# A change to a kernel

A Trainium2 kernel in raw Bass. Each change is traced through the code before it is run; then its result is given, and at the end why.

## The inputs

From the reference program:

~~~python
D_MODEL = 1024
BATCH = 1
SEQ = 2048
DEPTH = 2
DEC_BATCH = 1
DEC_SEQ = 64
PAST_LEN = 2048
CHUNK = 64
HEAD_DIM = 64
QBLK = 128
BRANCH_W = D_MODEL // 2
H_A = BRANCH_W // HEAD_DIM
A_BACK_CHUNKS = 8
A_WINDOW = A_BACK_CHUNKS * CHUNK
A_REL_CLIP = 128
H_B = BRANCH_W // HEAD_DIM
FORGET_BIAS_INIT = 4.0
H_C = BRANCH_W // HEAD_DIM
KV_C = max(1, H_C // 4)
C_WINDOW = 128
C_BACK_CHUNKS = C_WINDOW // CHUNK
H_D = BRANCH_W // HEAD_DIM
H_IDX = 4
D_IDX = 64
TOPK_MAX = 256
NUM_BUCKETS = 32
T5_MAX_DISTANCE = 128
NORM_EPS = 1e-6
NEG_INF = -1e30
N_AB = DEPTH - DEPTH // 2
N_CD = DEPTH // 2
D_A = H_A * HEAD_DIM
D_B = H_B * HEAD_DIM
D_C = H_C * HEAD_DIM
D_D = H_D * HEAD_DIM
D_MIX = D_A + D_B
AB_SIZES = (D_A, D_A, D_A, D_A, D_B, D_B, D_B, D_B, H_B)
CD_SIZES = (D_C, KV_C * HEAD_DIM, KV_C * HEAD_DIM, D_C, D_D, HEAD_DIM, HEAD_DIM, H_IDX * D_IDX, D_IDX, H_IDX, D_D)
P_AB = sum(AB_SIZES)
P_CD = sum(CD_SIZES)
kernel_name = 'hybrid_chunk_stream_encoder_step'
~~~

The reference program's inputs, by name, type and shape:

~~~text
x_prompt: float32 [1, 2048, 1024]
x_sample: float32 [1, 64, 1024]
cache_a_k: float32 [1, 1, 512, 8, 64]
cache_a_v: float32 [1, 1, 512, 8, 64]
cache_b_k: float32 [1, 1, 2048, 8, 64]
cache_b_v: float32 [1, 1, 2048, 8, 64]
cache_b_logf: float32 [1, 1, 2048, 8]
cache_c_k: float32 [1, 1, 128, 2, 64]
cache_c_v: float32 [1, 1, 128, 2, 64]
cache_d_k: float32 [1, 1, 2048, 64]
cache_d_v: float32 [1, 1, 2048, 64]
cache_d_idx: float32 [1, 1, 2048, 64]
norm_g: float32 [2, 1024]
w_in_ab: float32 [1, 1024, 4104]
b_forget: float32 [1, 8]
a_rel_table: float32 [1, 257, 8]
w_out_ab: float32 [1, 1024, 1024]
w_in_cd: float32 [1, 1024, 2756]
sinks_c: float32 [1, 8]
w_out_cd: float32 [1, 1024, 1024]
t5_table: float32 [32, 16]
final_g: float32 [1024]
~~~

## The kernel

This version passes the check below. Parts that the changes do not touch are left out, as marked.

~~~python
import numpy as np
import concourse.bass as bass
from concourse import mybir
from contextlib import ExitStack
F32 = mybir.dt.float32
BF16 = mybir.dt.bfloat16
F32R = mybir.dt.float32r
I32 = mybir.dt.int32
ALU = mybir.AluOpType
ACT = mybir.ActivationFunctionType
AX = mybir.AxisListType
P = 128
D = 1024
KT = D // P
SEQ = 2048
NB = SEQ // P + 1
LAST = NB - 1
ROWS = NB * P
HD = 64
PAIR = 2 * HD
HALF = D // 2
BANK = 512
CHUNK_TILES = BANK // P
TOPK = 256
NIDX = 4
RC = -(-ROWS // BANK)
TUNITS = HALF // P * RC
# ... lines 28 to 33 left out
FIRST_SEL = 2
# ... lines 35 to 38 left out
    def __init__(self, uses, slots):
        self.slots = slots
        self.per_pass = [len(range(s, uses, slots)) for s in range(slots)]
# ... lines 42 to 47 left out
def rows_of(ap):
    return ap.rearrange("(b p) c -> p b c", p=P)
class Ctx:
    pass
def allocate(nc, stack, prefix):
    sems = []
    def give_back():
        nc.clear_and_free_semaphores(sems)
        nc.all_engine_barrier()
    stack.callback(give_back)
    def sb(name, shape, dt=F32):
        return stack.enter_context(nc.sbuf_tensor(f"{prefix}_{name}", shape, dt))
    def ps(name, shape=(P, BANK), dt=F32):
        return stack.enter_context(nc.psum_tensor(f"{prefix}_{name}", list(shape), dt))
    def sem(name):
        sems.append(nc.alloc_semaphore(f"{prefix}_{name}"))
        return sems[-1]
    return sb, ps, sem
class BiasTiles:
    def __init__(self, nc, d, sb, ps, sem):
        self.nc, self.d = nc, d
        H = self.H = 8
        LA, LT = 768, 384
        self.lengths = (LA, LT)
        self.rev = sb("rev", [H, 257])
        self.t5 = sb("t5", [2 * H, 32])
        self.line_a = sb("line_a", [H, LA])
        self.line_t = sb("line_t", [2 * H, LT])
        self.line_d = sb("line_d", [2 * H, LT])
        self.flip = sb("flip", [P, P])
        self.widths = widths = [5 * P, 2 * P, 2 * P]
        self.tile = [sb(f"tile{k}", [P, H, w]) for k, w in enumerate(widths)]
        self.mask = sb("mask", [P, 5 * P])
        self.bank = [ps(f"bank{k}") for k in range(4)]
        self.loaded, self.lines, self.rel, self.stored, self.flipped, self.kept, self.out = (sem(n) for n in (
            "b_loaded", "b_lines", "b_relative", "b_stored", "b_flipped", "b_kept", "b_out"))
        self.backs = [sem(f"b_back_in{k}") for k in range(3)]
        self.pieces = [(k, h, c, min(w, c + BANK)) for k, w in enumerate(widths) for h in range(H)
                       for c in range(0, w, BANK)]
        self.ends = [max(n for n, x in enumerate(self.pieces) if x[0] == k) + 1 for k in range(3)]
# ... lines 88 to 106 left out
        for k, dst in enumerate((d.bias_a, d.bias_c, d.bias_d)):
# ... lines 108 to 125 left out
        for lo, hi, bucket in self.d.t5_runs:
# ... lines 127 to 133 left out
        dst, src = self.tile[k][:, h, c0:c1], self.bank[n % 4][:, 0:c1 - c0]
# ... lines 135 to 142 left out
def first_norm(nc, d, h_hi, h_lo):
    with ExitStack() as st:
        sb, ps, sem = allocate(nc, st, "norm1")
# ... lines 146 to 148 left out
        tiles = BiasTiles(nc, d, sb, ps, sem)
# ... lines 150 to 155 left out
        ident = sb("ident", [P, P])
        pT = [ps(f"pT{k}") for k in range(4)]
        consts, squared, varied, rooted, scaled, fixed, turned, kept, rounded, split = (sem(n) for n in (
            "consts", "squared", "varied", "rooted", "scaled", "fixed", "turned", "kept", "rounded", "split"))
        xin = [sem(f"xin{k}") for k in range(NX)]
        G = KT // CHUNK_TILES
# ... lines 162 to 257 left out
    units = [(j, n, c, r) for j, (kind, _) in enumerate(groups) for n, (c, r) in enumerate(group_units(kind))]
    NU = len(units)
# ... lines 260 to 313 left out
def project_semaphores(sem, banks=2):
# ... lines 315 to 317 left out
def project_ab(nc, d, h_hi, h_lo):
    GW = BANK // 2
    PASSES, GROUPS = 2, 4 * HALF // GW
    with ExitStack() as st:
        sb, ps, sem = allocate(nc, st, "ab")
        raw = sb("W_raw", [P, KT, GW])
# ... lines 324 to 335 left out
        small, fmm, fz, chain, exped, lned, gated, fsum, fst, wf_split = (sem(n) for n in (
            "small", "f_products", "f_logits", "f_chain", "f_exp", "f_ln", "f_gates", "f_sums", "f_stored", "wf_split"))
        raw_in, rounded, split, mm, passed_sp, passed_dve = (sem(n) for n in (
            "raw_in", "w_rounded", "w_split", "products", "passed_sp", "passed_dve"))
# ... lines 340 to 343 left out
        chunks = [(c, min(BANK, ROWS - c)) for c in range(0, ROWS, BANK)]
        units = []
# ... lines 346 to 348 left out
        NU = len(units)
# ... lines 350 to 352 left out
        def dest(i, j, n):
            kind, half = j // 2, j % 2
# ... lines 355 to 399 left out
        with nc.Block() as block:
            @block.sync
            def _(sp):
# ... lines 403 to 405 left out
                def load(at, i, j):
# ... lines 407 to 409 left out
                    src = d.w_ab[bass.ds(i * GROUPS + j, 1)].rearrange("g (k p) c -> p (g k) c", p=P)
# ... lines 411 to 440 left out
            def _(pe):
# ... lines 442 to 449 left out
                with pe.Fori(0, PASSES) as i:
                    for u, (j, n, c, r) in enumerate(units):
# ... lines 452 to 455 left out
                        if j < GROUPS // 2:
                            w = min(BANK, ROWS - r * BANK)
                            cols, rows = slice(c * P, (c + 1) * P), slice(r * BANK, r * BANK + w)
# ... lines 459 to 479 left out
            def _(dve):
# ... lines 481 to 483 left out
                nc.vector.tensor_tensor(wf_lo[:], wf[:], wf_hi[:].bitcast(F32), ALU.subtract).then_inc(wf_split, 1)
# ... lines 485 to 488 left out
                dve.wait_ge(fz, len(chunks))
                nc.vector.scalar_tensor_tensor(az[:], z[:], -1.0, z[:], ALU.mult, ALU.max).then_inc(chain, 1)
                dve.wait_ge(lned, 1)
                nc.vector.scalar_tensor_tensor(z[:], z[:], 0.0, az[:], ALU.min, ALU.subtract).then_inc(gated, 1)
                dve.wait_ge(gated, 1)
                nc.vector.tensor_copy(seq_s[:, SEQ:ROWS], z[:, SEQ:ROWS]).then_inc(chain, 1)
                nc.vector.tensor_tensor_scan(az[:], zero[:].broadcast_to([8, ROWS]), z[:], 0.0,
                                             ALU.add, ALU.subtract).then_inc(fsum, 1)
                dve.wait_ge(chain, 2)
                nc.vector.tensor_tensor_scan(seq_s[:], zero[:].broadcast_to([8, ROWS]), seq_s[:], 0.0,
                                             ALU.add, ALU.subtract).then_inc(fsum, 1)
                evacuate(dve, (1,), False, lambda eng, i, j: None if isinstance(i, int) else split_group(eng, i, j))
HEADS = 8
GROUP = BANK // P
# ... lines 503 to 514 stand in the diff
                self.units.append((h, blocks))
                begin = len(self.maxima)
                for i, b in enumerate(blocks):
                    start = max(0, b - BAND) if kind == "A" and b < LAST else 0
                    tiles = b + 1 - start if b < LAST else n_cache + 1
# ... lines 520 to 534 left out
                for t, i0, wide in pieces:
                    if wide > room:
                        self.chunks.append((u, []))
                        room = GROUP
                    self.chunks[-1][1].append((t, i0, wide, GROUP - room))
# ... lines 540 to 549 stand in the diff
        self.max_at = [[] for _ in range(NT)]
        self.rows_at = [[] for _ in range(NT)]
        for u in range(len(self.early), len(self.units)):
            begin = max(due[u - 1], 0)
            steps = due[u] - begin
            mine = list(self.max_of[u])
            for s in range(steps):
# ... lines 557 to 569 stand in the diff
                order.append(("row", u - 1))
        order.append(("row", self.early[-1]))
        for c in range(NT):
            order += self.max_at[c] + [("row", u) for u in self.rows_at[c]]
            order += [("bias", h, x) for h in self.bias_at[c] for x in range(2)]
        self.use = {x: n for n, x in enumerate(order)}
# ... lines 576 to 585 stand in the diff
        return [(at, len(o), self.find(o)) for o, at in runs]
    @staticmethod
    def find(wanted):
        for x in range(len(BIAS_ORDER) - len(wanted) + 1):
# ... lines 590 to 624 stand in the diff
        mx = [sb(f"mx{k}", [P, GROUP, 8]) for k in pair]
        nm = [sb(f"nm{k}", [P, GROUP, 1]) for k in pair]
        shift = [sb(f"shift{k}", [P, GROUP, FORGET], F32R) for k in pair]
# ... lines 628 to 631 left out
        p_t = [ps(f"p_t{k}") for k in range(3)]
# ... lines 633 to 635 left out
        forget_in = [sem(f"forget_in{k}") for k in pair]
        v_in = [sem(f"v_in{k}") for k in pair]
        (consts, fixed, ident_kept, rounded, copied, q_split, k_split, scored, s_free, negated, shifted, t_done, exped, valued, o_kept,
         turned, inverted, o_out, o_stored) = (sem(n) for n in (
            "consts", "fixed", "ident_kept", "rounded", "q_copied", "q_split", "k_split", "scored", "s_free", "negated", "shifted", "t_done",
            "exped", "valued", "o_kept", "turned", "inverted", "o_out", "o_stored"))
# ... lines 642 to 652 stand in the diff
                sp.wait_ge(k_split, 2 * h + 1)
            elif n == 1 and h:
                sp.wait_ge(k_split, 2 * h)
            elif h:
                sp.wait_ge(q_split, h)
# ... lines 658 to 676 stand in the diff
            if h >= 2:
                sp.wait_ge(s_free, plan.max_of[plan.units_of[h - 2][-1]][-1] + 1)
                sp.wait_ge(bias_turned, 2 * (h - 1))
            sp.dma_start(bias[j][:], d.bias_a[h]).then_inc(bias_in[j], 16)
        def value_loads(pool, h):
            j = h % 2
            if h >= 2:
                pool.wait_ge(valued, plan.last_of_head[h - 2] + 1)
# ... lines 685 to 705 stand in the diff
                                           q_a[j][HD:P, :].bitcast(F32), ALU.mult, ALU.subtract).then_inc(q_split, 1)
# ... lines 707 to 715 stand in the diff
                if isinstance(last, int):
                    pe.wait_ge(s_free, last + 1)
                elif last[0] == "row":
                    pe.wait_ge(row_kept, last[1] + 1)
                else:
                    pe.wait_ge(bias_kept, 2 * last[1] + last[2] + 1)
        with nc.Block() as block:
# ... lines 723 to 750 stand in the diff
                        while at < len(BIAS_ORDER):
                            n = 1
                            while at + n < len(BIAS_ORDER) and BIAS_ORDER[at + n] == BIAS_ORDER[at] + n:
                                n += 1
                            first = BIAS_ORDER[at]
                            done = nc.gpsimd.tensor_copy(bias_t[j][:, at * P:(at + n) * P], bias_t[j][:, first * P:(first + n) * P])
                            at += n
# ... lines 758 to 765 stand in the diff
                def maximum(m):
                    u, i, _, a, n = plan.maxima[m]
                    h, blocks = plan.units[u]
                    j, b, g = h % 2, blocks[i], plan.use[m]
# ... lines 770 to 790 stand in the diff
                        done = nc.tensor.matmul(out, q_b[j][:, rows], lo[:, ks], start=False,
                                                stop=(x + 1 == len(parts) and not diagonal))
                    if diagonal:
                        done = nc.tensor.matmul(p_s[g % 2][:, (n - 1) * P:n * P], identb[:], tri[:], start=False, stop=True)
                    done.then_inc(scored, 1)
                def shift_row(u):
                    blocks, g = plan.units[u][1], plan.use["row", u]
# ... lines 798 to 803 left out
                def turn_bias(h):
                    j = h % 2
                    pe.wait_ge(bias_in[j], 16 * (h // 2 + 1))
                    for x, offsets in enumerate((range(0, 4), range(4, 5))):
                        g = plan.use["bias", h, x]
                        bank_free(pe, g)
                        for n, o in enumerate(offsets):
                            done = nc.tensor.transpose(p_s[g % 2][:, n * P:(n + 1) * P],
                                                       bias[j][:, (BAND - o) * P:(BAND - o + 1) * P], ident[:])
                        done.then_inc(bias_turned, 1)
                def scores(c):
                    u, pieces = plan.chunks[c]
                    h, blocks = plan.units[u]
                    j = h % 2
# ... lines 818 to 829 stand in the diff
                        if diagonal:
                            done = nc.tensor.matmul(p_t[c % 3][:, at * P:(at + 1) * P], identb[:], tri_t[:],
                                                    start=False, stop=x + 1 == len(pieces))
                    done.then_inc(t_done, 1)
                def values(c):
                    u, pieces = plan.chunks[c]
                    h, blocks = plan.units[u]
                    j = h % 2
                    if c == plan.chunks_of[u][0] and u >= 2:
                        pe.wait_ge(o_kept, u - 1)
                    if c == plan.first_of_head[h]:
                        pe.wait_ge(v_in[j], 16 * 3 * (h // 2 + 1))
                    pe.wait_ge(exped, c + 1)
                    for x, (t, i0, n, at) in enumerate(pieces):
# ... lines 844 to 850 stand in the diff
                    done.then_inc(valued, 1)
                def turn(u):
                    pe.wait_ge(o_kept, u + 1)
                    if u >= 1:
                        pe.wait_ge(o_out, u)
                    for i in range(len(plan.units[u][1])):
                        done = nc.tensor.transpose(p_x[:, i * P:i * P + VW], o_t[u % 2][:, i * P:(i + 1) * P], ident[0:VW, 0:VW])
# ... lines 858 to 866 stand in the diff
                    if n:
                        shift_row(u - 1)
# ... lines 869 to 883 left out
                for u in plan.turn_at[NT] + plan.turn_at[NT + 1]:
                    turn(u)
            @block.scalar
# ... lines 887 to 896 stand in the diff
                    g = plan.use["row", u]
                    w = len(blocks) * P
                    act.wait_ge(row_turned, u + 1)
                    nc.scalar.activation(q_b[h % 2][SHIFT:FORGET, blocks[0] * P:blocks[0] * P + w],
                                         p_s[g % 2][SHIFT:FORGET, 0:w], ACT.Copy).then_inc(row_kept, 1)
                def keep(u):
                    w = len(plan.units[u][1]) * P
                    act.wait_ge(valued, plan.chunks_of[u][-1] + 1)
                    if u >= 2:
                        act.wait_ge(turned, u - 1)
                    nc.scalar.activation(o_t[u % 2][:, 0:w], p_o[u % 2][0:VW, 0:w], ACT.Copy).then_inc(o_kept, 1)
                act.wait_ge(fixed, FIXED)
# ... lines 909 to 922 left out
            def _(dve):
                def reduce(m):
                    u, i, nth, a, n = plan.maxima[m]
# ... lines 926 to 935 stand in the diff
                            dve.wait_ge(s_free, m - 1)
                        if m == plan.max_of[plan.units_of[h][0]][0]:
# ... lines 938 to 941 left out
                def negate(u):
                    n = len(plan.units[u][1])
                    nths = plan.maxima[plan.max_of[u][-1]][2] + 1
                    hi, lo = (shift[u % 2][:, 0:n, SHIFT + x:SHIFT + x + 1] for x in range(2))
# ... lines 946 to 951 left out
                    nc.vector.tensor_copy(hi, nm[u % 2][:, 0:n, :]).then_inc(negated, 1)
                    dve.wait_ge(negated, 2 * u + 2)
                    nc.vector.tensor_tensor(lo, nm[u % 2][:, 0:n, :], hi.bitcast(F32), ALU.subtract).then_inc(shifted, 1)
                def keep_bias(h):
                    j = h % 2
                    for x, w in enumerate((BANK, P)):
                        g = plan.use["bias", h, x]
                        if h >= 2:
                            dve.wait_ge(bias_laid, h - 1)
                        dve.wait_ge(bias_turned, 2 * h + x + 1)
                        nc.vector.tensor_copy(bias_t[j][:, x * BANK:x * BANK + w], p_s[g % 2][:, 0:w]).then_inc(bias_kept, 1)
                def add_bias(c):
                    h = plan.units[plan.chunks[c][0]][0]
                    if c == plan.first_of_head[h]:
                        dve.wait_ge(bias_laid, h + 1)
                    if c >= NST:
                        dve.wait_ge(exped, c - NST + 1)
                    dve.wait_ge(t_done, c + 1)
                    for at, n, x in plan.bias_runs(c):
                        done = nc.vector.tensor_tensor(s_t[c % NST][:, at * P:(at + n) * P], p_t[c % 3][:, at * P:(at + n) * P],
                                                       bias_t[h % 2][:, x * P:(x + n) * P], ALU.add)
                    done.then_inc(t_biased, 1)
                def output(u):
                    h, blocks = plan.units[u]
                    n, p = len(blocks), h // 2
                    view = p_x[:].rearrange("p (i c) -> p i c", c=P)
# ... lines 978 to 984 stand in the diff
                                            ).then_inc(o_out, 1)
                for j in pair:
                    nc.vector.memset(k_b[j][HD:AUX, :].bitcast(F32), 1.0).then_inc(fixed, 1)
                    nc.vector.memset(c_b[j][HD:AUX, :].bitcast(F32), 1.0).then_inc(fixed, 1)
                    nc.vector.memset(q_b[j][HD:AUX, :].bitcast(F32), 1.0).then_inc(fixed, 1)
                    nc.vector.memset(v[j][:, :, HD:VW], 1.0).then_inc(fixed, 1)
                    nc.vector.memset(v_c[j][:, :, HD:VW], 1.0).then_inc(fixed, 1)
# ... lines 992 to 1013 stand in the diff
                        if m == plan.max_of[plan.maxima[m][0]][-1]:
                            negate(plan.maxima[m][0])
                    for h in plan.bias_at[c]:
# ... lines 1017 to 1023 left out
class BlockPlan:
    def __init__(self, kind, n_cache):
        self.n_cache = n_cache
        self.units = [(b, x) for b in range(NB) for x in range(2)]
        self.parts, self.parts_of = [], []
        self.fills, self.fills_of = [], []
        self.chunks, self.chunks_of = [], []
# ... lines 1031 to 1052 left out
        self.tiles = [b + 1 if b < LAST else n_cache + 1 for b in range(NB)]
        NT = len(self.chunks)
        AHEAD = 5
# ... lines 1056 to 1079 left out
        order = [("mask", b, k) for b in self.early_blocks for k in turns(b)]
# ... lines 1081 to 1089 left out
        self.order = order
        self.masks_before = [sum(len(turns(x)) for x in range(b)) for b in range(NB + 1)]
        self.last_part = [self.fills[f][1][-1] for f in range(len(self.fills))]
def attention_by_blocks(nc, d, kind, q_first, key_srcs, out_dst):
    n_cache = {"C": 1, "D": SEQ // P}[kind]
    plan = BlockPlan(kind, n_cache)
    NT, NU = len(plan.chunks), len(plan.units)
    NK = {"C": 2, "D": 1}[kind]
    SHIFT = HD
    AUX = HD + 2
    VW = HD + 1
    NQ, NPT, NST, NMASK, NES = 3, 4, 3, 3, 8
    with ExitStack() as st:
        sb, ps, sem = allocate(nc, st, "att" + kind)
        pair, kvs = range(2), range(NK)
        ident = sb("ident", [P, P])
        ident_r = sb("ident_r", [P, P], F32R)
        raw = [sb(f"raw{k}", [P, RC * BANK]) for k in pair]
        k_a = [sb(f"k_a{g}", [P, ROWS], F32R) for g in kvs]
        k_b = [sb(f"k_b{g}", [AUX, ROWS], F32R) for g in kvs]
        c_a = [sb(f"c_a{g}", [P, n_cache * P], F32R) for g in kvs]
        c_b = [sb(f"c_b{g}", [AUX, n_cache * P], F32R) for g in kvs]
        v = [sb(f"v{g}", [P, NB, VW]) for g in kvs]
        v_c = [sb(f"v_c{g}", [P, n_cache, VW]) for g in kvs]
        q_raw = [sb(f"q_raw{k}", [P, HEADS, P]) for k in pair]
        q_a = [sb(f"q_a{k}", [P, HEADS, P], F32R) for k in range(NQ)]
        q_b = [sb(f"q_b{k}", [AUX, HEADS, P], F32R) for k in range(NQ)]
        only_q = sb("only_q", [AUX, 1])
        bias = sb("bias", [P, HEADS, 2 * P])
        bias_t = sb("bias_t", [P, 2, HEADS, P])
        pt = [sb(f"pt{k}", [P, BANK]) for k in range(NPT)]
        s_t = [sb(f"s_t{k}", [P, BANK]) for k in range(NST)]
        junk = [sb(f"junk{k}", [P, BANK], BF16) for k in pair]
# ... lines 1123 to 1133 left out
        else:
            identb = sb("identb", [P, P], BF16)
# ... lines 1136 to 1140 left out
        p_t = [ps(f"p_t{k}") for k in range(3)]
# ... lines 1142 to 1153 left out
        o_stored = [sem(f"o_stored{k}") for k in pair]
        N_CONST = 48
        FIXED = 4 * NK + 2 + 2
# ... lines 1157 to 1160 left out
        def key_loads(sp, m):
# ... lines 1162 to 1164 left out
            own, cached = key_srcs(g)[0:2]
# ... lines 1166 to 1187 left out
        def store(sp, b):
            sp.wait_ge(o_out, 2 * b + 2)
            sp.dma_start(out_dst(b), o[b % 2][:]).then_inc(o_stored[b % 2], 16)
# ... lines 1191 to 1282 left out
                def operands(x, b, t):
                    g = group(x)
                    if b < LAST or t == n_cache:
                        k0 = t if b < LAST else LAST
                        return k_a[g], k_b[g], k0
                    return c_a[g], c_b[g], t
                def turn_bias():
                    for n in range(4):
                        bank = (p_t + [p_x])[n]
                        for y in range(4):
                            h = n % 2 * 4 + y
                            col = (1 - n // 2) * P
                            done = nc.tensor.transpose(bank[:, y * P:(y + 1) * P], bias[:, h, col:col + P], ident[:])
                        done.then_inc(bias_turned, 1)
# ... lines 1297 to 1352 left out
                def values(c):
                    u, t = plan.chunks[c]
                    b, x = plan.units[u]
                    first, last = plan.chunks_of[u][0], plan.chunks_of[u][-1]
                    if c == first and u >= 2:
                        pe.wait_ge(o_kept, u - 1)
                    if c == 0:
                        pe.wait_ge(v_in, 16 * 3 * NK)
                    g = group(x)
                    pe.wait_ge(exped, c + 1)
                    if b < LAST:
                        left = v[g][:, t, :]
                    else:
                        left = v_c[g][:, t, :] if t < n_cache else v[g][:, LAST, :]
                    nc.tensor.matmul(p_o[u % 2][0:VW, :], left, pt[c % NPT][:], start=(c == first), stop=(c == last)
                                     ).then_inc(valued, 1)
# ... lines 1369 to 1486 left out
                def keep_bias():
                    for n in range(4):
                        dve.wait_ge(bias_turned, n + 1)
                        bank = (p_t + [p_x])[n]
                        nc.vector.tensor_copy(bias_t[:, n // 2, n % 2 * 4:n % 2 * 4 + 4, :],
                                              bank[:].rearrange("p (h n) -> p h n", n=P)).then_inc(bias_kept, 1)
# ... lines 1493 to 1529 left out
                def add_bias(c):
                    u, t = plan.chunks[c]
                    b, x = plan.units[u]
                    n, hs = plan.tiles[b] - 1 - t, slice(x * GROUP, (x + 1) * GROUP)
                    if c >= NST:
                        dve.wait_ge(exped, c - NST + 1)
                    dve.wait_ge(t_done, c + 1)
                    if kind == "C":
                        src = bias_t[:, n, hs, :]
                    elif n < 2:
                        dve.wait_ge(near_k, b + 1)
                        src = near_t[b % 2][:, n, hs, :]
                    else:
                        if t == 0:
                            dve.wait_ge(mask_kept, plan.masks_before[b + 1])
                        src = msk_t[b % 2][:, t * P:(t + 1) * P].unsqueeze(1).broadcast_to([P, GROUP, P])
                    view = lambda ap: ap.rearrange("p (h n) -> p h n", n=P)
                    nc.vector.tensor_tensor(view(s_t[c % NST][:]), view(p_t[c % 3][:]), src, ALU.add).then_inc(t_biased, 1)
# ... lines 1548 to 1606 left out
def mix_out(nc, d, tag, o_dram, gate_of, w_dram, x_dram, g_dram, hT, rows_dram):
    final = hT is None
    with ExitStack() as st:
        sb, ps, sem = allocate(nc, st, tag)
        W_hi, W_lo = sb("W_hi", [P, KT, D], F32R), sb("W_lo", [P, KT, D], F32R)
        ident = sb("ident", [P, P])
        g = sb("g", [P, D] if final else [P, KT])
        expo = sb("expo", [P, 1])
        pair = range(2)
# ... lines 1616 to 1623 left out
        raw = sq + xn
# ... lines 1625 to 1628 left out
        G = KT // CHUNK_TILES
# ... lines 1630 to 1632 left out
        consts, fixed, passed_sp = sem("consts"), sem("fixed"), sem("passed_sp")
# ... lines 1634 to 1828 left out
        sb, ps, sem = allocate(nc, st, "ix")
# ... lines 1830 to 1848 left out
        sb, ps, sem = allocate(nc, st, "is")
# ... lines 1850 to 1862 left out
        units = []
# ... lines 1864 to 1993 left out
    junk = [sb(f"junk{k}", [P, ROWS], BF16) for k in range(2)]
    rank = sb("rank", [P, ROWS])
    step, counted, signed, sent, order = (sem(n) for n in ("step", "counted", "signed", "sent", "order"))
# ... lines 1997 to 2104 left out
def project_cd(nc, d, hT, sc):
    with ExitStack() as st:
        sb, ps, sem = allocate(nc, st, "cd")
# ... lines 2108 to 2162 left out
def t5_runs():
    half, exact, far = 16, 8, 128
# ... lines 2165 to 2171 left out
def encoder_step(nc, d):
    d.t5_runs = t5_runs()
    def units_of(units, first, rows):
        return units[bass.ds(first, RC), rows].rearrange("r p c -> p r c")
    def half(j):
        return slice(j * HD, (j + 1) * HD)
    def tiles_of(ap):
        return ap.rearrange("(t p) c -> p t c", p=P)
    with ExitStack() as st:
# ... lines 2181 to 2195 stand in the diff
        sc = [st.enter_context(nc.sbuf_tensor(f"score{b}", [P, (b + 1) * P], F32)) for b in SEL_BLOCKS]
        project_index(nc, d, hT)
        index_scores(nc, d, sc)
# ... lines 2199 to 2211 left out
def kernel(**inputs):
# ... lines 2213 to 2227 left out
    def scratch(name, shape, dt=F32, kind="Internal"):
# ... lines 2229 to 2239 left out
    cols = _np.concatenate([_np.arange(g * HALF, (g + 1) * HALF) for g in (0, 1, 3, 2, 4, 5, 7, 6)])
# ... lines 2241 to 2294 left out
    y, logf, k1, v1, kq, vw = (r.results[0]["t_" + n] for n in outs)
    p, s = slice(0, SEQ), slice(SEQ, SEQ + 64)
    def lay(block, rows, heads):
        part = block[rows]
        shape = (1, 1, part.shape[0]) + ((heads, HD) if heads else (HD,))
# ... lines 2300 to 2314 left out
~~~

## The check

Each version is built for the chip and then run in the instruction-level simulator with its race detector on. The run must end, and the outputs must be finite and agree with the reference within bounds. A version can fail by a data race, a semaphore race, a deadlock, NaN or inf, wrong values, a read of memory that it has not written, or a refusal by the build. The simulator fills memory that was never written with NaN and refuses most reads of bytes that still belong to an earlier tile. The race detector takes semaphore waits and drains, with what follows from them, as order. Queue order serves between TensorE's matmuls and transposes, except in the row-tile case below; on another engine it does not order a compute instruction's write after an earlier compute instruction's read, whatever the distance. It also counts as data races, when nothing orders them, two engines on one PSUM bank and 32-partition quadrant, reads included; two matmuls from different row tiles of one tiling mode into one bank and quadrant; and two Pool instructions in which different Q7 cores both read or both write the same 16 partitions, the cores being counted from each operand's start partition. A wait on an engine's compute instruction covers its earlier compute instructions. Most reads of SBUF or PSUM bytes last written under another tensor's name are refused, padding included.

## Change 1, to the kernel above

~~~diff
--- before.py
+++ after.py
@@ -503,12 +503,13 @@
 BAND = 4
 BIAS_ORDER = (0, 1, 2, 3, 4, 0, 1, 2, 4, 0, 2, 3, 4, 0, 1, 3, 4)
 class KeyPlan:
-    def __init__(self, kind, n_cache):
-        self.n_cache = n_cache
+    def __init__(self, caches):
+        self.kinds = [kind for kind in "AB" for _ in range(HEADS)]
+        self.n_cache = [caches[kind] for kind in self.kinds]
         self.units = []
         self.maxima, self.max_of = [], []
         self.chunks, self.chunks_of = [], []
-        for h in range(HEADS):
+        for h, (kind, n_cache) in enumerate(zip(self.kinds, self.n_cache)):
             for first in range(0, NB, GROUP):
                 blocks = list(range(first, min(first + GROUP, LAST))) if first < LAST else [LAST]
                 u = len(self.units)
@@ -540,10 +541,10 @@
                     room -= wide
                 self.chunks_of.append(range(begin, len(self.chunks)))
         NT = len(self.chunks)
-        self.units_of = [[u for u, x in enumerate(self.units) if x[0] == h] for h in range(HEADS)]
+        self.units_of = [[u for u, x in enumerate(self.units) if x[0] == h] for h in range(2 * HEADS)]
         self.width = [max(at + n for _, _, n, at in pieces) * P for _, pieces in self.chunks]
-        self.last_of_head = [max(c for c in range(NT) if self.units[self.chunks[c][0]][0] == h) for h in range(HEADS)]
-        self.first_of_head = [min(c for c in range(NT) if self.units[self.chunks[c][0]][0] == h) for h in range(HEADS)]
+        self.last_of_head = [max(c for c in range(NT) if self.units[self.chunks[c][0]][0] == h) for h in range(2 * HEADS)]
+        self.first_of_head = [min(c for c in range(NT) if self.units[self.chunks[c][0]][0] == h) for h in range(2 * HEADS)]
         AHEAD = 5
         due = [mine[0] - AHEAD for mine in self.chunks_of]
         self.early = [u for u in range(len(self.units)) if due[u] <= 0]
@@ -557,13 +558,12 @@
                 self.max_at[begin + s] += mine[len(mine) * s // steps:len(mine) * (s + 1) // steps]
             self.rows_at[due[u] + 1].append(u)
         self.bias_at = [[] for _ in range(NT)]
-        if kind == "A":
-            for h in range(1, HEADS):
-                self.bias_at[self.first_of_head[h] - 2 * AHEAD].append(h)
+        for h in range(1, HEADS):
+            self.bias_at[self.first_of_head[h] - 2 * AHEAD].append(h)
         self.turn_at = [[] for _ in range(NT + 2)]
         for u, mine in enumerate(self.chunks_of):
             self.turn_at[mine[-1] + 2].append(u)
-        order = [("bias", 0, x) for x in range(2)] if kind == "A" else []
+        order = [("bias", 0, x) for x in range(2)]
         for n, u in enumerate(self.early):
             order += list(self.max_of[u])
             if n:
@@ -576,10 +576,10 @@
         self.order = order
     def bias_runs(self, c):
         u, pieces = self.chunks[c]
-        blocks = self.units[u][1]
+        h, blocks = self.units[u]
         part = []
         for t, i0, n, at in pieces:
-            o = blocks[0] + i0 - t if blocks[0] < LAST else self.n_cache - t
+            o = blocks[0] + i0 - t if blocks[0] < LAST else self.n_cache[h] - t
             part.append((tuple(range(o, o + n)), at))
         whole = sum((o for o, _ in part), ())
         runs = [(whole, 0)] if self.find(whole) is not None else part
@@ -590,35 +590,35 @@
             if BIAS_ORDER[x:x + len(wanted)] == wanted:
                 return x
         return None
-def attention_by_keys(nc, d, kind, q_src, k_src, v_src, ck_src, cv_src, n_cache, out_dst):
-    plan = KeyPlan(kind, n_cache)
+def attention_by_keys(nc, d, caches, q_src, k_src, v_src, ck_src, cv_src, out_dst):
+    plan = KeyPlan(caches)
+    NH, kinds, n_cache, WIDEST = 2 * HEADS, plan.kinds, plan.n_cache, max(caches.values())
     NT, NU = len(plan.chunks), len(plan.units)
     SHIFT = HD
     FORGET = HD + 2
-    AUX = HD + 4 if kind == "B" else FORGET
+    AUX = HD + 4
     VW = HD + 1
     with ExitStack() as st:
-        sb, ps, sem = allocate(nc, st, "att" + kind)
+        sb, ps, sem = allocate(nc, st, "attAB")
         pair = range(2)
         ident = sb("ident", [P, P])
-        if kind == "B":
-            identb, tri, tri_t = (sb(n, [P, P], BF16) for n in ("identb", "tri", "tri_t"))
-        else:
-            NST = 3
-            bias = [sb(f"bias{j}", [P, (BAND + 1) * P]) for j in pair]
-            bias_t = [sb(f"bias_t{j}", [P, len(BIAS_ORDER) * P]) for j in pair]
-            s_t = [sb(f"s_t{k}", [P, BANK]) for k in range(NST)]
-            junk = [sb(f"junk{k}", [P, BANK], BF16) for k in pair]
+        identb, tri, tri_t = (sb(n, [P, P], BF16) for n in ("identb", "tri", "tri_t"))
+        NST = 3
+        bias = [sb(f"bias{j}", [P, (BAND + 1) * P]) for j in pair]
+        bias_t = [sb(f"bias_t{j}", [P, len(BIAS_ORDER) * P]) for j in pair]
+        s_t = [sb(f"s_t{k}", [P, BANK]) for k in range(NST)]
+        junk = [sb(f"junk{k}", [P, BANK], BF16) for k in pair]
         raw = [sb(f"raw{k}", [P, RC * BANK]) for k in pair]
         q_a = [sb(f"q_a{j}", [P, ROWS], F32R) for j in pair]
         q_b = [sb(f"q_b{j}", [AUX, ROWS], F32R) for j in pair]
         k_a = [sb(f"k_a{j}", [P, ROWS], F32R) for j in pair]
         k_b = [sb(f"k_b{j}", [AUX, ROWS], F32R) for j in pair]
-        c_a = [sb(f"c_a{j}", [P, n_cache * P], F32R) for j in pair]
-        c_b = [sb(f"c_b{j}", [AUX, n_cache * P], F32R) for j in pair]
+        c_a = [sb(f"c_a{j}", [P, WIDEST * P], F32R) for j in pair]
+        c_b = [sb(f"c_b{j}", [AUX, WIDEST * P], F32R) for j in pair]
         v = [sb(f"v{j}", [P, NB, VW]) for j in pair]
-        v_c = [sb(f"v_c{j}", [P, n_cache, VW]) for j in pair]
-        only_q = sb("only_q", [FORGET, 1])
+        v_c = [sb(f"v_c{j}", [P, WIDEST, VW]) for j in pair]
+        only_q = sb("only_q", [AUX, 1])
+        shown = sb("shown", [AUX, 1])
         ident_r = sb("ident_r", [P, P], F32R)
         NPT = 4
         pt = [sb(f"pt{k}", [P, BANK]) for k in range(NPT)]
@@ -642,11 +642,11 @@
         row_turned, row_kept, bias_turned, bias_kept, bias_laid, t_biased = (sem(n) for n in (
             "row_turned", "row_kept", "bias_turned", "bias_kept", "bias_laid", "t_biased"))
         bias_in = [sem(f"bias_in{k}") for k in pair]
-        N_CONST = 64 if kind == "B" else 16
+        N_CONST = 64
         ITEMS = 3
-        FIXED = 2 * 5 + 2 + 2
-        SPAN = plan.first_of_head[1] - plan.first_of_head[0]
-        places = {plan.first_of_head[h] + SPAN * (1 + 2 * n) // 9: (h + 1, n) for h in range(HEADS - 1) for n in range(ITEMS)}
+        FIXED = 2 * 5 + 2 + 2 + 4
+        span = lambda h: plan.last_of_head[h] + 1 - plan.first_of_head[h]
+        places = {plan.first_of_head[h] + span(h) * (1 + 2 * n) // 9: (h + 1, n) for h in range(NH - 1) for n in range(ITEMS)}
         def item_loads(sp, h, n):
             m = ITEMS * h + n
             if n == 2:
@@ -658,19 +658,17 @@
             src = (k_src, q_src, ck_src)[n](h)
             for half in (slice(0, HD), slice(HD, P)):
                 if n == 2:
-                    dst = raw[m % 2][half, 0:n_cache * P]
+                    dst = raw[m % 2][half, 0:n_cache[h] * P]
                 else:
                     dst = raw[m % 2][half, :].rearrange("p (r c) -> p r c", c=BANK)
                 sp.dma_start(dst, src).then_inc(raw_in[m % 2], 16)
         def forget_loads(sp, h):
             j = h % 2
-            if h == 0:
-                sp.wait_ge(fixed, FIXED)
-            if h >= 2:
-                sp.wait_ge(valued, plan.last_of_head[h - 2] + 1)
-            for dst, src in ((k_b[j][FORGET:AUX, 0:SEQ], d.nf[0, :, h, 0:SEQ]),
-                             (k_b[j][FORGET:AUX, SEQ:ROWS], d.nf[1, :, h, SEQ:ROWS]),
-                             (c_b[j][FORGET:AUX, :], d.nf[1, :, h, 0:SEQ])):
+            sp.wait_ge(valued, plan.last_of_head[h - 2] + 1)
+            g = h - HEADS
+            for dst, src in ((k_b[j][FORGET:AUX, 0:SEQ], d.nf[0, :, g, 0:SEQ]),
+                             (k_b[j][FORGET:AUX, SEQ:ROWS], d.nf[1, :, g, SEQ:ROWS]),
+                             (c_b[j][FORGET:AUX, :], d.nf[1, :, g, 0:SEQ])):
                 sp.dma_start(dst.bitcast(F32), src).then_inc(forget_in[j], 16)
         def bias_loads(sp, h):
             j = h % 2
@@ -685,21 +683,21 @@
             prompt, own = v_src(h)
             pool.dma_start(v[j][:, 0:LAST, 0:HD], prompt).then_inc(v_in[j], 16)
             pool.dma_start(v[j][:, LAST, 0:HD], own).then_inc(v_in[j], 16)
-            pool.dma_start(v_c[j][:, :, 0:HD], cv_src(h)).then_inc(v_in[j], 16)
+            pool.dma_start(v_c[j][:, 0:n_cache[h], 0:HD], cv_src(h)).then_inc(v_in[j], 16)
         def store(sp, p):
-            sp.wait_ge(o_out, (2 * p + 2) * (NU // HEADS))
+            sp.wait_ge(o_out, (2 * p + 2) * (NU // NH))
             sp.dma_start(out_dst(p), o[p % 2][:]).then_inc(o_stored, 16)
         def round_item(act, h, n):
             j, m = h % 2, ITEMS * h + n
             act.wait_ge(raw_in[m % 2], 32 * (m // 2 + 1))
             if h >= 2:
                 act.wait_ge(valued, plan.last_of_head[h - 2] + 1)
-            hi, w, scale = ((k_a, ROWS, 1.0), (q_a, ROWS, HD ** -0.5), (c_a, n_cache * P, 1.0))[n]
-            nc.scalar.activation(hi[j][:], raw[m % 2][:, 0:w], ACT.Copy, scale=scale).then_inc(rounded, 1)
+            hi, w, scale = ((k_a, ROWS, 1.0), (q_a, ROWS, HD ** -0.5), (c_a, n_cache[h] * P, 1.0))[n]
+            nc.scalar.activation(hi[j][:, 0:w], raw[m % 2][:, 0:w], ACT.Copy, scale=scale).then_inc(rounded, 1)
         def split_queries(dve, h):
             j, m = h % 2, ITEMS * h + 1
             dve.wait_ge(rounded, m + 1)
-            nc.vector.tensor_scalar(q_b[j][0:FORGET, :], q_a[j][0:FORGET, :].bitcast(F32), only_q[:, 0:1], None,
+            nc.vector.tensor_scalar(q_b[j][0:FORGET, :], q_a[j][0:FORGET, :].bitcast(F32), only_q[0:FORGET, 0:1], None,
                                     ALU.mult).then_inc(copied, 1)
             dve.wait_ge(copied, h + 1)
             nc.vector.scalar_tensor_tensor(q_a[j][HD:P, :], raw[m % 2][HD:P, 0:ROWS], HD ** -0.5,
@@ -707,9 +705,11 @@
         def split_keys(pool, h, n):
             j, m = h % 2, ITEMS * h + n
             pool.wait_ge(rounded, m + 1)
-            hi, lo, w = ((k_a, k_b, ROWS), None, (c_a, c_b, n_cache * P))[n]
-            nc.gpsimd.tensor_tensor(lo[j][0:HD, :], raw[m % 2][0:HD, 0:w], hi[j][0:HD, :].bitcast(F32), ALU.subtract
+            hi, lo, w = ((k_a, k_b, ROWS), None, (c_a, c_b, n_cache[h] * P))[n]
+            nc.gpsimd.tensor_tensor(lo[j][0:HD, 0:w], raw[m % 2][0:HD, 0:w], hi[j][0:HD, 0:w].bitcast(F32), ALU.subtract
                                     ).then_inc(k_split, 1)
+        def kind_of(c):
+            return kinds[plan.units[plan.chunks[c][0]][0]]
         def bank_free(pe, g):
             if g >= 2:
                 last = plan.order[g - 2]
@@ -723,28 +723,28 @@
             @block.sync
             def _(sp):
                 sp.dma_start(ident[:], d.ident).then_inc(consts, 16)
-                if kind == "B":
-                    for dst, src in ((identb, d.identb), (tri, d.tri), (tri_t, d.tri_t)):
-                        sp.dma_start(dst[:], src).then_inc(consts, 16)
-                for h in range(HEADS):
-                    if kind == "A":
+                for h in range(NH):
+                    if kinds[h] == "A":
                         bias_loads(sp, h)
                     for n in range(ITEMS):
                         item_loads(sp, h, n)
-                        if n == 1 and kind == "B":
+                        if h == 0 and n == 1:
+                            for dst, src in ((identb, d.identb), (tri, d.tri), (tri_t, d.tri_t)):
+                                sp.dma_start(dst[:], src).then_inc(consts, 16)
+                        if n == 1 and kinds[h] == "B":
                             forget_loads(sp, h)
                     if h % 2 == 1 and h >= 3:
                         store(sp, h // 2 - 1)
-                store(sp, HEADS // 2 - 1)
-                sp.wait_ge(o_stored, 16 * (HEADS // 2))
+                store(sp, NH // 2 - 1)
+                sp.wait_ge(o_stored, 16 * (NH // 2))
             @block.gpsimd
             def _(pool):
                 pool.wait_ge(fixed, FIXED)
-                for h in range(HEADS):
+                for h in range(NH):
                     value_loads(pool, h)
                     split_keys(pool, h, 0)
                     split_keys(pool, h, 2)
-                    if kind == "A":
+                    if kinds[h] == "A":
                         j = h % 2
                         pool.wait_ge(bias_kept, 2 * h + 2)
                         at = BAND + 1
@@ -758,8 +758,9 @@
                         done.then_inc(bias_laid, 1)
             @block.tensor
             def _(pe):
-                def operands(j, b, t):
-                    if b < LAST or t == n_cache:
+                def operands(h, b, t):
+                    j = h % 2
+                    if b < LAST or t == n_cache[h]:
                         k0 = t if b < LAST else LAST
                         return k_a[j], k_b[j], slice(k0 * P, (k0 + 1) * P)
                     return c_a[j], c_b[j], slice(t * P, (t + 1) * P)
@@ -770,21 +771,21 @@
                     if m == 0 or plan.units[plan.maxima[m - 1][0]][0] != h:
                         pe.wait_ge(k_split, 2 * h + 1)
                         pe.wait_ge(q_split, h + 1)
-                        if kind == "B":
-                            pe.wait_ge(forget_in[j], 16 * 3 * (h // 2 + 1))
+                        if kinds[h] == "B":
+                            pe.wait_ge(forget_in[j], 16 * 3 * ((h - HEADS) // 2 + 1))
                     if b == LAST and a == 0:
                         pe.wait_ge(k_split, 2 * h + 2)
                     bank_free(pe, g)
-                    tiles = b + 1 if b < LAST else n_cache + 1
+                    tiles = b + 1 if b < LAST else n_cache[h] + 1
                     rows = slice(b * P, (b + 1) * P)
                     if b < LAST:
                         parts = [(0, k_a[j], k_b[j], a, n)]
                     else:
-                        old = min(n, n_cache - a)
+                        old = min(n, n_cache[h] - a)
                         parts = [(0, c_a[j], c_b[j], a, old)] if old > 0 else []
-                        if a + n > n_cache:
+                        if a + n > n_cache[h]:
                             parts.append((n - 1, k_a[j], k_b[j], LAST, 1))
-                    diagonal = kind == "B" and a + n == tiles
+                    diagonal = kinds[h] == "B" and a + n == tiles
                     for x, (at, hi, lo, k0, w) in enumerate(parts):
                         out, ks = p_s[g % 2][:, at * P:(at + w) * P], slice(k0 * P, (k0 + w) * P)
                         nc.tensor.matmul(out, q_a[j][:, rows], hi[:, ks], start=(x == 0), stop=False)
@@ -818,12 +819,12 @@
                     if c == plan.chunks_of[u][0]:
                         pe.wait_ge(row_kept, u + 1)
                     if c >= 3:
-                        pe.wait_ge(exped if kind == "B" else t_biased, c - 2)
+                        pe.wait_ge(exped if kind_of(c - 3) == "B" else t_biased, c - 2)
                     for x, (t, i0, n, at) in enumerate(pieces):
-                        hi, lo, ks = operands(j, blocks[0], t)
+                        hi, lo, ks = operands(h, blocks[0], t)
                         cols = slice((blocks[0] + i0) * P, (blocks[0] + i0 + n) * P)
                         out = p_t[c % 3][:, at * P:(at + n) * P]
-                        diagonal = kind == "B" and t == (blocks[i0] if blocks[0] < LAST else n_cache)
+                        diagonal = kinds[h] == "B" and t == (blocks[i0] if blocks[0] < LAST else n_cache[h])
                         nc.tensor.matmul(out, hi[:, ks], q_a[j][:, cols], start=(x == 0), stop=False)
                         done = nc.tensor.matmul(out, lo[:, ks], q_b[j][:, cols], start=False,
                                                 stop=not diagonal and x + 1 == len(pieces))
@@ -844,7 +845,7 @@
                         if blocks[0] < LAST:
                             left = v[j][:, t, :]
                         else:
-                            left = v_c[j][:, t, :] if t < n_cache else v[j][:, LAST, :]
+                            left = v_c[j][:, t, :] if t < n_cache[h] else v[j][:, LAST, :]
                         end = c == plan.chunks_of[u][-1] and x + 1 == len(pieces)
                         done = nc.tensor.matmul(p_o[u % 2][0:VW, i0 * P:(i0 + n) * P], left, pt[c % NPT][:, at * P:(at + n) * P],
                                                 start=(c == plan.chunks_of[u][0] and x == 0), stop=end)
@@ -858,9 +859,8 @@
                     done.then_inc(turned, 1)
                 pe.wait_ge(consts, N_CONST)
                 pe.wait_ge(fixed, FIXED)
-                pe.wait_ge(ident_kept, 1)
-                if kind == "A":
-                    turn_bias(0)
+                pe.wait_ge(ident_kept, 2)
+                turn_bias(0)
                 for n, u in enumerate(plan.early):
                     for m in plan.max_of[u]:
                         maximum(m)
@@ -887,10 +887,10 @@
             def _(act):
                 def exponent(c):
                     w = plan.width[c]
-                    act.wait_ge(t_done if kind == "B" else t_biased, c + 1)
+                    act.wait_ge(t_done if kind_of(c) == "B" else t_biased, c + 1)
                     if c >= NPT:
                         act.wait_ge(valued, c - NPT + 1)
-                    src = p_t[c % 3] if kind == "B" else s_t[c % NST]
+                    src = p_t[c % 3] if kind_of(c) == "B" else s_t[c % NST]
                     nc.scalar.activation(pt[c % NPT][:, 0:w], src[:, 0:w], ACT.Exp).then_inc(exped, 1)
                 def keep_row(u):
                     h, blocks = plan.units[u]
@@ -926,10 +926,10 @@
                     g = plan.use[m]
                     dve.wait_ge(scored, m + 1)
                     out, src = mx[u % 2][:, i, nth:nth + 1], p_s[g % 2][:, 0:n * P]
-                    if kind == "B":
+                    h, blocks = plan.units[u]
+                    if kinds[h] == "B":
                         nc.vector.tensor_reduce(out, src, AX.X, ALU.max).then_inc(s_free, 1)
                     else:
-                        h, blocks = plan.units[u]
                         b = blocks[i]
                         col = (a - b + BAND if b < LAST else a) * P
                         if m >= 2:
@@ -978,7 +978,7 @@
                     dve.wait_ge(turned, u + 1)
                     nc.vector.reciprocal(rs[u % 2][:, 0:n, :], view[:, 0:n, HD:VW]).then_inc(inverted, 1)
                     dve.wait_ge(inverted, u + 1)
-                    if u % (2 * NU // HEADS) == 0 and p >= 2:
+                    if u % (2 * NU // NH) == 0 and p >= 2:
                         dve.wait_ge(o_stored, 16 * (p - 1))
                     nc.vector.tensor_tensor(o[p % 2][:, blocks[0]:blocks[0] + n, h % 2 * HD:(h % 2 + 1) * HD],
                                             view[:, 0:n, 0:HD], rs[u % 2][:, 0:n, :].broadcast_to([P, n, HD]), ALU.mult
@@ -992,22 +992,27 @@
                 for k in pair:
                     nc.vector.memset(shift[k][:].bitcast(F32), 0.0).then_inc(fixed, 1)
                 nc.vector.memset(only_q[0:HD, :], 1.0).then_inc(fixed, 1)
-                nc.vector.memset(only_q[HD:FORGET, :], 0.0).then_inc(fixed, 1)
+                nc.vector.memset(only_q[HD:AUX, :], 0.0).then_inc(fixed, 1)
+                dve.wait_ge(consts, 16)
+                nc.vector.tensor_reduce(shown[HD:AUX, :], ident[HD:AUX, HD:FORGET], AX.X, ALU.max).then_inc(ident_kept, 1)
+                dve.wait_ge(ident_kept, 1)
+                dve.wait_ge(fixed, FIXED - 4)
+                for tile, w in ((k_b, ROWS), (c_b, WIDEST * P)):
+                    for j in pair:
+                        nc.vector.tensor_scalar(tile[j][HD:AUX, :], tile[j][HD:AUX, :].bitcast(F32), shown[HD:AUX, 0:1], None,
+                                                ALU.mult).then_inc(fixed, 1)
                 dve.wait_ge(fixed, FIXED)
-                dve.wait_ge(consts, N_CONST)
                 nc.vector.tensor_copy(ident_r[:], ident[:]).then_inc(ident_kept, 1)
-                if kind == "A":
-                    keep_bias(0)
+                keep_bias(0)
                 split_queries(dve, 0)
                 for u in plan.early:
                     for m in plan.max_of[u]:
                         reduce(m)
                     negate(u)
-                if kind == "A":
-                    add_bias(0)
-                    add_bias(1)
+                add_bias(0)
+                add_bias(1)
                 for c in range(NT):
-                    if kind == "A" and c + 2 < NT:
+                    if c + 2 < NT and kind_of(c + 2) == "A":
                         add_bias(c + 2)
                     for m in plan.max_at[c]:
                         reduce(m)
@@ -2181,15 +2186,15 @@
         h_hi, h_lo = (st.enter_context(nc.sbuf_tensor(n, [P, KT, ROWS], F32R)) for n in ("h_hi", "h_lo"))
         first_norm(nc, d, h_hi, h_lo)
         project_ab(nc, d, h_hi, h_lo)
-    for g, (kind, ck, cv) in enumerate((("A", d.cache_a_k, d.cache_a_v), ("B", d.cache_b_k, d.cache_b_v))):
-        attention_by_keys(nc, d, kind,
-                          lambda h, g=g: units_of(d.q1[g], h // 2 * RC, half(h % 2)),
-                          lambda h, g=g: units_of(d.k1[g], h // 2 * RC, half(h % 2)),
-                          lambda h, g=g: (tiles_of(d.v1[g][0:SEQ, h * HD:(h + 1) * HD]), d.v1[g][SEQ:ROWS, h * HD:(h + 1) * HD]),
-                          lambda h, ck=ck: ck[h * HD:(h + 1) * HD, :],
-                          lambda h, cv=cv: tiles_of(cv[:, h * HD:(h + 1) * HD]),
-                          ck.shape[1] // P,
-                          lambda p, g=g: rows_of(d.o[:, p * PAIR + g * HALF:(p + 1) * PAIR + g * HALF]))
+    cached = ((d.cache_a_k, d.cache_a_v), (d.cache_b_k, d.cache_b_v))
+    cols = lambda h: slice(h % HEADS * HD, (h % HEADS + 1) * HD)
+    attention_by_keys(nc, d, {"A": d.cache_a_k.shape[1] // P, "B": SEQ // P},
+                      lambda h: units_of(d.q1[h // HEADS], h % HEADS // 2 * RC, half(h % 2)),
+                      lambda h: units_of(d.k1[h // HEADS], h % HEADS // 2 * RC, half(h % 2)),
+                      lambda h: (tiles_of(d.v1[h // HEADS][0:SEQ, cols(h)]), d.v1[h // HEADS][SEQ:ROWS, cols(h)]),
+                      lambda h: cached[h // HEADS][0][cols(h), :],
+                      lambda h: tiles_of(cached[h // HEADS][1][:, cols(h)]),
+                      lambda p: rows_of(d.o[:, p * PAIR:(p + 1) * PAIR]))
     with ExitStack() as st:
         hT = st.enter_context(nc.sbuf_tensor("hT_cd", [P, KT, ROWS], F32))
         mix_out(nc, d, "mix1", d.o, (d.gate1[0], d.gate1[1]), d.w_out_ab, d.x, d.g2, hT, d.x1)
~~~

### Trace

1. Hunks in order.
- `KeyPlan(caches)`: one plan for 16 heads, kinds A then B, with a per-head `n_cache`. `units_of`, `first_of_head` and `last_of_head` span 16 heads. `bias_at` and the two bias turns are now unconditional.
- `bias_runs`: uses `self.n_cache[h]`.
- Allocation: the A and B tensors coexist, `AUX` = 68, caches are `WIDEST` wide, `shown` is new.
- `N_CONST` = 64, `FIXED` = 18, `places` uses a per-head span.
- `item_loads`, `value_loads`, `round_item`, `split_keys`: cache widths follow the head. `forget_loads` loses its `fixed` wait and indexes `nf` by `g`. `store` divides by `NH`.
- SP: `identb`, `tri`, `tri_t` move behind the head 0 query load. Pool and PE choose by `kinds[h]`.
- PE: `ident_kept` target is 2. ACT picks `t_done` or `t_biased`.
- DVE: reduce by kind, `only_q[HD:AUX]`, a wait `consts` 16, `shown`, four in-place multiplies, and the `N_CONST` wait removed.
- `encoder_step`: one call; outputs at `p * PAIR`.

2. Does it fit? Bytes per partition: idents and tri 512+768+512 = 1792; bias 5120; bias_t 17408; s_t 6144; junk 2048; raw 20480; q_a, q_b, k_a, k_b 69632; c_a, c_b 32768; v and v_c 17160; pt 8192; mx, nm, shift 2400. That is 183144. The hidden `o_t` and `o` look like 4096+17408, giving about 204650 against about 212,800. About 8 KB remains. PSUM appears to stay at two `p_s`, three `p_t`, two `p_o` and one `p_x`.

3. Are auxiliary rows 66 and 67 right for A? `q_b[HD:AUX]` is memset to 1, and `split_queries` touches only rows 0..65. `k_b` and `c_b` rows 64..67 start at 1. `shown` is the row maximum of `ident[64:68, 64:66]`: 1, 1, 0, 0. The multiply leaves shift rows 1 and forget rows 0, so A gains 1*0. Operands all start at partition 64, and the in-place input and output coincide exactly. For B, rows 66 and 67 are replaced by `nf`. Values are correct, provided `ident` had landed.

4. `fixed` arithmetic: 10 memsets in the pair loop, 2 shift, 2 only_q = 14 = `FIXED - 4`; four multiplies give 18. `wait_ge(fixed, 14)` orders the memsets before the multiplies, and `wait_ge(ident_kept, 1)` orders `shown`. The identity copy raises `ident_kept` to 2, matching PE's target.

5. `forget_loads` without its `fixed` wait: the first call is h = 8, behind `valued` of head 6. PE issued those products after `pe.wait_ge(fixed, FIXED)`, so the DMA follows the multiplies. It also follows A's last read of buffer j = 0. Head 8 waits `forget_in[0]` for 16*3*1 = 48, head 10 for 96. The cache source has 2048 columns and `c_b` has 16*128 = 2048.

6. The A to B border, with first B chunk c = F. `scores(F)` waits `t_biased` F-2, because chunk F-3 is A; `t_biased` counts every A chunk from 0, so it reaches that. `scores(F+3)` waits `exped` F+1. `add_bias` stops where `kind_of(c + 2)` turns B, while `exponent(F)` waits `t_done` F+1 and reads `p_t[F % 3]`. Last trip: `scores(NT-1)` waits `exped` NT-3. The counts agree and no bank is reused early.

7. Scheduling lists: an A head has about 3+5+5+5+2 = 20 chunks, so `places` falls at offsets 2, 6 and 11, with distinct keys. NU = 80, so `2*NU//NH` = 10 and store p waits `10*(p+1)`. The last, p = 7, waits 80. Output columns for p = 4..7 start at 512, as B's did. Bias turns serve only heads 0..7, and Pool waits `bias_kept` 2h+2 only there. No cycle appears.

8. Now `consts`. SP issues `sp.dma_start(ident[:], d.ident).then_inc(consts, 16)`, then for h = 0 the bias, key and query loads, then three more DMAs on `consts`. Does SP wait in between? `bias_loads` waits only for h >= 2. `item_loads` waits `k_split` for n = 2, and otherwise only when h is nonzero. Head 0, n = 0 and n = 1 pass with no wait. So all four `consts` DMAs can be in flight together.

9. DVE executes `dve.wait_ge(consts, 16)` and then reads `ident` into `shown`. The total will be 64. Is 16 proof that `ident` landed? The Trainium skill's DMA page says each participating engine raises the semaphore separately, that completion is not FIFO per issuing engine, and that two DMAs in flight on one semaphore can let a wait pass before the first has fully landed. For instance, 15 increments from `ident` and one from `identb`, or 16 from `identb`, satisfy 16.

10. Could something close this indirectly? DVE's preceding memsets cover thousands of elements, which delays the wait but orders nothing. The delay also makes it likely that later increments are already in `consts` when the wait is examined. Nothing DVE waits on before that line comes from SP. The old `dve.wait_ge(consts, N_CONST)` counted every increment; that wait is removed. PE's wait for 64 counts them all but comes from another engine and guards only PE's reads. The DVE wait stays open to different increments.

11. Is a comparable partial wait present elsewhere? `output` waits `o_stored` 16*(p-1) while store p-1 may already be issued; printed lines do not order that either. In time, store p-1 sits behind later loads and a Pool split, so its increments probably arrive after the wait. That makes the checker's strictness uncertain, but does not order step 9.

12. Weighing: space, shapes, auxiliary rows, border counts and stores hold on the printed lines. The one fault found is `wait_ge(consts, 16)` against 64 unseparated increments. It is a semaphore race by rule, and the read of `ident` would be its data consequence. The forecast is a semaphore race report, with doubt over whether the detector treats one queue's DMA increments as ordered.

Verdict before the run: it fails with a semaphore race (chance of passing: 36 in 100).

### Result

The version failed with a semaphore race.

~~~text
SemaphoreRace: DVE (I-14566) waits for semaphore $106 attAB_consts >= 16, which can be met by SP (I-5753) (incremented it to 16) and also by SP (I-5761) (incremented it to 64): on hardware the wait may pass after either.
~~~

## Trying a fix

Steps 8 and 9 found it: I-5753 and I-5761 are likely the `ident` and `tri_t` loads; the message's 16 and 64 are `consts` totals. DVE must count all 64. Step 11's `o_stored` wait has the same slip; one semaphore per parity keeps the uncounted neighbouring store out.

~~~diff
--- before.py
+++ after.py
@@ -635,9 +635,10 @@
         raw_in = [sem(f"raw_in{k}") for k in pair]
         forget_in = [sem(f"forget_in{k}") for k in pair]
+        o_stored = [sem(f"o_stored{k}") for k in pair]
         v_in = [sem(f"v_in{k}") for k in pair]
         (consts, fixed, ident_kept, rounded, copied, q_split, k_split, scored, s_free, negated, shifted, t_done, exped, valued, o_kept,
-         turned, inverted, o_out, o_stored) = (sem(n) for n in (
+         turned, inverted, o_out) = (sem(n) for n in (
             "consts", "fixed", "ident_kept", "rounded", "q_copied", "q_split", "k_split", "scored", "s_free", "negated", "shifted", "t_done",
-            "exped", "valued", "o_kept", "turned", "inverted", "o_out", "o_stored"))
+            "exped", "valued", "o_kept", "turned", "inverted", "o_out"))
         row_turned, row_kept, bias_turned, bias_kept, bias_laid, t_biased = (sem(n) for n in (
             "row_turned", "row_kept", "bias_turned", "bias_kept", "bias_laid", "t_biased"))
@@ -687,5 +688,5 @@
         def store(sp, p):
             sp.wait_ge(o_out, (2 * p + 2) * (NU // NH))
-            sp.dma_start(out_dst(p), o[p % 2][:]).then_inc(o_stored, 16)
+            sp.dma_start(out_dst(p), o[p % 2][:]).then_inc(o_stored[p % 2], 16)
         def round_item(act, h, n):
             j, m = h % 2, ITEMS * h + n
@@ -737,5 +738,6 @@
                         store(sp, h // 2 - 1)
                 store(sp, NH // 2 - 1)
-                sp.wait_ge(o_stored, 16 * (NH // 2))
+                for j in pair:
+                    sp.wait_ge(o_stored[j], 16 * (NH // 4))
             @block.gpsimd
             def _(pool):
@@ -980,5 +982,5 @@
                     dve.wait_ge(inverted, u + 1)
                     if u % (2 * NU // NH) == 0 and p >= 2:
-                        dve.wait_ge(o_stored, 16 * (p - 1))
+                        dve.wait_ge(o_stored[p % 2], 16 * (p // 2))
                     nc.vector.tensor_tensor(o[p % 2][:, blocks[0]:blocks[0] + n, h % 2 * HD:(h % 2 + 1) * HD],
                                             view[:, 0:n, 0:HD], rs[u % 2][:, 0:n, :].broadcast_to([P, n, HD]), ALU.mult
@@ -994,5 +996,5 @@
                 nc.vector.memset(only_q[0:HD, :], 1.0).then_inc(fixed, 1)
                 nc.vector.memset(only_q[HD:AUX, :], 0.0).then_inc(fixed, 1)
-                dve.wait_ge(consts, 16)
+                dve.wait_ge(consts, N_CONST)
                 nc.vector.tensor_reduce(shown[HD:AUX, :], ident[HD:AUX, HD:FORGET], AX.X, ALU.max).then_inc(ident_kept, 1)
                 dve.wait_ge(ident_kept, 1)
~~~

At 64, `consts` has no uncounted increment, and SP reaches all four loads without waiting on DVE, so no cycle arises. Each `o_stored` semaphore counts four stores, 64 in all; store p follows the DVE wait for store p-2, since it needs the outputs of pair p. One semaphore is added. The remaining risk is a fault later in the merged pass, especially at the border between heads 7 and 8, which the first report hid. Chance of passing: 77 in 100.

The patched version passed the check.

The run confirms that a DVE wait for all of `consts` and an `o_stored` semaphore per parity pass the check; on a chip the version was not run. The patch cures the fault. DVE gives up building `shown` once `ident` alone has landed; a separate semaphore for `ident` would keep that. No run tested the `o_stored` hunks alone. The plan's claim that the `o_stored` wait "has the same slip" is not borne out. SP issues store `p - 1` only after `k_split` reaches `2 * h + 1` for head `h = 2p + 1`. That count follows ACT's full `raw_in` wait for that head's keys, whose loads SP issues after store `p - 2`. The Trainium skill's DMA page says that a semaphore increment lands only after every earlier write of its DMA engine. So where these DMAs run on all 16 engines, store `p - 1` comes after the increments that DVE counts. Tying the two instruction numbers to `ident` and `tri_t` guesses at unprinted numbering.

## Why change 1 failed

The deciding rule is the check's own: a wait for a count is a race when an increment that it did not count is ordered neither after the wait nor after the increments that it counted, and the wait can also be met by it. Before the change, DVE waited for `N_CONST`, the full count in each call, so no increment was left uncounted.

A chip could be harmed too: `shown` could come from stale `ident` bytes and spoil auxiliary rows of `k_b` and `c_b` (not run).

The trace in hindsight. The forecast was right, and steps 8 and 9 decided it. Step 2 leaned on a guess at the hidden `o_t` and `o`, and step 7's "No cycle appears" on partly left-out schedules. Step 9's first example stands. Its second, 16 increments from `identb`, does not where both loads run on all 16 engines: each engine's increment for `identb` lands after its own for `ident`. The doubt in step 12 is settled: in the message, issue from SP alone does not order these increments. Step 11 is wrong that the printed lines leave store `p - 1` unordered, if its DMAs run on all 16 engines: the `raw_in` and `k_split` waits place it after the counted stores. The kernel before the change passed with that shared semaphore, and the patched version's pass does not say whether the split was needed.

To carry over. When a wait counts only part of the increments of a shared DMA semaphore, check that each uncounted increment is ordered after the wait or after the increments that the wait counts. If one is ordered after neither, the partial count does not prove that the first transfer has landed.
